# Two kinds of attention heads followed by a product-key expert layer

A Trainium2 kernel in Tile, and a series of changes to it. Each change is traced through the code, then its result is given.

The kernel projects most tokens with weights split into a high and a low float32r half, runs two kinds of attention heads, merges them under gates, and then applies a layer of 128 × 128 experts chosen by top-k product keys. Part of the tokens fetch their expert rows by indirect DMA, spread over the program by `gather_lane` and `due`. For the rest, `scatter()` writes gate totals into the DRAM tile `g_scr`, and the A, D, R and V items compute expert activations, multiply them by slabs of `g_scr` and accumulate the output in PSUM. The item loop runs in a manual schedule that fixes the order on four engines; in each pass it reads gates three items ahead, splits the next item's weights, advances the work list and then issues the matmuls. Tile derives the waits between engines from the order in which the code accesses each tile.

## The inputs

The reference program's inputs, by name, type and shape:

~~~text
x: float32 [1, 512, 2048]
meta_tokens: float32 [16, 2048]
norm_mix: float32 [1, 2048]
w_in: float32 [1, 2048, 7176]
b_forget: float32 [1, 8]
fox_q_gain: float32 [1, 128]
fox_k_gain: float32 [1, 128]
sb_out_gain: float32 [1, 1024]
fox_out_gain: float32 [1, 1024]
w_out: float32 [1, 2048, 2048]
norm_ffn: float32 [1, 2048]
peer_w_query: float32 [1, 2048, 2048]
peer_sub_keys: float32 [1, 8, 2, 128, 128]
peer_u: float32 [1, 16384, 2048]
peer_v: float32 [1, 16384, 2048]
~~~

## The kernel

This version passes the check below. Parts that the changes do not touch are left out, as marked.

~~~python
import math
from contextlib import ExitStack
import concourse.bass as bass
import concourse.tile as tile
from concourse import mybir
from concourse.masks import make_identity
from concourse._compat import with_exitstack
F32 = mybir.dt.float32
F32R = mybir.dt.float32r
BF16 = mybir.dt.bfloat16
I32 = mybir.dt.int32
U32 = mybir.dt.uint32
AF = mybir.ActivationFunctionType
OP = mybir.AluOpType
AX = mybir.AxisListType
PSUM = bass.MemoryType.PSUM
DRAM = bass.MemoryType.DRAM
P = 128
T = 512
NM = 16
S = T + NM
NE = 128
TE = NE - NM
TL = T - TE
D = 2048
KD = D // P
NH = 8
NTB = 4
B = TL // NTB
TOPK = 16
PH = 8
TD0 = 64
TD = TL - TD0
NDB = NTB - 1
BP = TD // NDB
BS = [0] + [TD0 + b * BP for b in range(NDB)]
NG = P // TD0
SL = P // NG
EPS = 1e-6
NEG = -1e30
H = D // 2
NAP = 10
GATES = 1
NS = 40
NT2 = 10
GRATE = 0.3
GRATE_Q = 0.0
WA = 1.3
JC = 16
LEAD = JC // 2 + 1
NSC = (4, 5)
AHEAD = 3
class Lanes:
    def __init__(self):
        self.q = {}
    def add(self, lane, gen, wait, m=False):
        self.q.setdefault(lane, []).append([gen, wait, m])
    def _step(self, lane):
        t = self.q[lane][0]
        try:
            t[1], t[2] = next(t[0])
        except StopIteration:
            self.q[lane].pop(0)
            return True
        return False
    def piece(self):
        m_used = False
        for lane in list(self.q):
            if not self.q[lane]:
                continue
            if self.q[lane][0][1] > 0:
                self.q[lane][0][1] -= 1
            while self.q[lane]:
                t = self.q[lane][0]
                if t[1] > 0 or (t[2] and m_used):
                    break
                m_used = m_used or t[2]
                self._step(lane)
    def catch_up(self, lane, n):
        while len(self.q.get(lane, ())) > n:
            self._step(lane)
    def drain(self, keep=()):
        while any(q for lane, q in self.q.items() if lane not in keep):
            for lane in list(self.q):
                if self.q[lane] and lane not in keep:
                    self._step(lane)
@with_exitstack
def hymba_peer(ctx: ExitStack, tc: tile.TileContext, xT, w_in, w_fl, b_fg, g_mix, g_q, g_k, g_merge,
               w_out, g_ffn, gf_row, w_q, keysT, uT, u, v, xe, out):
    nc = tc.nc
    def pool(name, bufs=1, **kw):
        return tc.tile_pool(name=name, bufs=bufs, **kw)
    cst = ctx.enter_context(pool("cst"))
    wp = ctx.enter_context(pool("wp", 3))
    rlx = ExitStack()
    rl = rlx.enter_context(pool("rl"))
    scr = ctx.enter_context(pool("scr", 1, space=DRAM))
    psZ = ctx.enter_context(pool("psZ", 2, space=PSUM))
    g_scr = scr.tile([P, P, TD], F32, name="g_scr")
    a_scr = scr.tile([P, P, TD], F32, name="a_scr")
    h_scr = scr.tile([TD0, D], F32, name="h_scr")
    kv_scr = scr.tile([16, 4, P, NE], F32, name="kv_scr")
    ht_scr = scr.tile([KD, P, TD], F32, name="ht_scr")
    nc.scalar.preload_act_table_set("natural_log_exp_and_others")
    ident = cst.tile([P, P], F32, name="ident")
    make_identity(nc, ident)
    identb = cst.tile([P, P], BF16, name="identb")
# ... lines 108 to 111 left out
    ones = cst.tile([P, P], F32, name="ones")
    nc.vector.memset(ones, 1.0)
    eps = cst.tile([P, 1], F32, name="eps")
    nc.vector.memset(eps, EPS)
    tmpc = tmpp.tile([P, P], F32, name="tmpc")
    nones = fc.tile([P, P], F32R, name="nones")
    nc.vector.memset(tmpc, -1.0)
    nc.vector.tensor_copy(nones, tmpc)
    ntri = fc.tile([P, P], F32R, name="ntri")
    tmpd = tmpp.tile([P, P], F32, name="tmpd")
# ... lines 122 to 124 left out
    msb = fc.tile([P, 2 * B], BF16, name="msb")
# ... lines 126 to 128 left out
    mfx = fc.tile([P, B], BF16, name="mfx")
    nc.gpsimd.memset(mfx, 0.0)
    nc.gpsimd.affine_select(mfx, mfx, pattern=[[-1, B]], compare_op=OP.is_ge, fill=NEG,
                            base=0, channel_multiplier=1)
    sel = fc.tile([NS, NH], F32R, name="sel")
    self32 = [tmpp.tile([NS, NH], F32, name=f"self{i}") for i in range(2)]
    for i in range(2):
        nc.vector.memset(self32[i], -1.0)
        nc.gpsimd.affine_select(self32[i], self32[i], pattern=[[-1, NH]], compare_op=OP.is_equal, fill=0.0,
                                base=-32 * i, channel_multiplier=1)
    nc.vector.tensor_tensor(sel, self32[0], self32[1], op=OP.add)
    iota16 = cst.tile([P, TOPK], F32, name="iota16")
    nc.gpsimd.iota(iota16, pattern=[[1, TOPK]], base=0, channel_multiplier=0,
                   allow_small_or_imprecise_dtypes=True)
    tcol = cst.tile([P, NDB], F32, name="tcol")
    nc.gpsimd.iota(tcol, pattern=[[BP, NDB]], base=0, channel_multiplier=1,
                   allow_small_or_imprecise_dtypes=True)
    zero = rl.tile([P, BP], F32, name="zero")
    nc.gpsimd.memset(zero, 0.0)
    tmp.close()
    gmix = cst.tile([P, KD], F32, name="gmix")
    gffn = cst.tile([P, KD], F32, name="gffn")
    gmer = cst.tile([P, KD], F32, name="gmer")
    gq = cst.tile([P, 1], F32, name="gq")
    gqs = cst.tile([P, 1], F32, name="gqs")
    scale = 1.0 / math.sqrt(P)
    gk = cst.tile([P, 1], F32, name="gk")
    bfg = cst.tile([NH, 1], F32, name="bfg")
    def rsqrt(pl, ss, n, shape, tag):
        r = slice(0, ss.shape[0])
        def tl(n):
            if callable(pl):
                return pl(shape, F32, n + tag)[r]
            return pl.tile(shape, F32, name=n + tag, tag=n, bufs=1)[r]
# ... lines 163 to 171 left out
        return y
    def split(hi, lo, src, lo_eng=None):
        nc.scalar.copy(hi, src)
        (lo_eng or nc.vector).tensor_tensor(lo, src, hi.bitcast(F32), op=OP.subtract)
    lanes = Lanes()
    ordered = {mybir.EngineType.PE, mybir.EngineType.Pool}
    stx = ExitStack()
# ... lines 179 to 182 left out
    def pj(name):
        return psF.tile([P, 512], F32, name=name, tag="pj", bufs=4)
    def pmisc(name):
        return psF.tile([P, 512], F32, name=name, tag="m", bufs=1)
    def project(wsrc, hh, hl, ranges, nm, lo_eng=None, ps=None, hfs=(0, 1)):
        ps = ps or [pj(f"pj_{nm}_{i}") for i in range(len(ranges))]
        for hf in hfs:
            wr = wp.tile([P, KD // 2, P], F32, name=f"wr_{nm}_{hf}", tag="wr", bufs=2)
            nc.sync.dma_start(wr, wsrc[:, hf * 8:hf * 8 + 8, :])
            for qd in range(2):
                wh = wp.tile([P, 4, P], F32R, name=f"wh_{nm}_{hf}{qd}", tag="wh", bufs=4)
                wl = wp.tile([P, 4, P], F32R, name=f"wl_{nm}_{hf}{qd}", tag="wl", bufs=4)
                split(wh, wl, wr[:, qd * 4:qd * 4 + 4, :], lo_eng)
                for kk in range(4):
                    k = hf * 8 + qd * 4 + kk
                    for n, (wt, ht) in enumerate(((wh, hh), (wh, hl), (wl, hh))):
                        for i, (lo, hi) in enumerate(ranges):
                            nc.tensor.matmul(ps[i][:, :hi - lo], wt[:, kk, :], ht[k][:, lo:hi],
                                             start=(k == 0 and n == 0), stop=(k == KD - 1 and n == 2))
                lanes.piece()
        return ps
    def pass3(ah, al, bh, bl):
        return ((ah, bh), (ah, bl), (al, bh))
    def topk(qp, nm, nb, n, scf, put):
        def tl(x, shape, dt=F32):
            return qp.tile([P] + shape, dt, name=f"{x}_{nm}", tag=x, bufs=1)[:n]
# ... lines 209 to 246 left out
        for p in range(2):
            oh = qp.tile([P, nb * TOPK, TOPK], F32, name=f"oh_{nm}{p}", tag="oh", bufs=1)[:n]
# ... lines 249 to 257 left out
    rstd = rl.tile([P, TL], F32, name="rstd")
    fcs = rl.tile([NS, S], F32R, name="fcs")
    nc.vector.memset(fcs.bitcast(F32), 0.0)
    fce = rl.tile([NH, 1], F32, name="fce")
    pe = ctx.enter_context(pool("pe", 1, side="right"))
    hbe = pe.tile([P, D], F32, name="hbe")
    acce = pe.tile([P, D], F32, name="acce")
    g0e = pe.tile([P, P], F32, name="g0e")
    dotse = pe.tile([P, P], F32, name="dotse")
    coefe = pe.tile([P, P], F32, name="coefe")
    idxe = pe.tile([P, P], I32, name="idxe")
# ... lines 269 to 271 left out
    flh = eb.tile([P, KD, NH], F32R, name="flh")
    fll = eb.tile([P, KD, NH], F32R, name="fll")
    rese = eb.tile([P, 3, P], F32, name="rese")
    ecx = ExitStack()
    ec = ecx.enter_context(pool("ec", 1, side="right"))
    mTe = ec.tile([P, KD, TE], F32, name="mTe")
    bhe = ec.tile([P, KD, TE], F32, name="bhe")
    rsm = ec.tile([P, 2], F32, name="rsm")
    eax = ExitStack()
    ea = eax.enter_context(pool("ea", 1, side="right"))
    hhe = ea.tile([P, KD, NE], F32, name="hhe")
    ssqe = ea.tile([P, NE], F32, name="ssqe")
    sse = ea.tile([P, 4], F32, name="sse")
    rce = ea.tile([P, 4], F32, name="rce")
    W = 4 * TE
    def te(shape, dtype, name):
        return ea.tile(shape, dtype, name=name, tag="te", bufs=8)
    def sm(shape, dtype, name):
        return ea.tile(shape, dtype, name=name, tag="sm", bufs=10)
    msbe = ea.tile([P, 4, TE], BF16, name="msbe")
# ... lines 292 to 294 left out
    mfxe = ea.tile([P, 4, NE], BF16, name="mfxe")
# ... lines 296 to 313 left out
    def project_e(src, hx, ps, m, k0=0, k1=KD):
        for kq in range(k0, k1, 4):
            wr = ec.tile([P, 4, 4, P], F32, name=f"wre_{ps.name}{kq}", tag="wre", bufs=5)
            nc.sync.dma_start(wr, src[:, :, kq:kq + 4, :].rearrange("c p k m -> p c k m"))
            for kk in range(4):
                k = kq + kk
                a = hx[:, k, :]
                nc.tensor.matmul(ps[:m].rearrange("p (c m) -> p c m", m=P), a[:, a.shape[-1] - m:], wr[:, :, kk, :],
                                 start=(k == k0), stop=(k == k1 - 1))
            lanes.piece()
        return ps
    def e_tiles(nm, g):
        return [ea.tile([P, 4, NE], F32R, name=f"e{nm}{x}{g}", tag=f"e{nm[1]}{x}", bufs=2) for x in "hl"]
    def keep(g, nm, hl):
        c = 4 * g + (8 if nm[0] == "f" else 0)
        for i, t in enumerate(hl):
            nc.sync.dma_start(kv_scr[c:c + 4, (0 if nm[1] == "k" else 2) + i].rearrange("c p m -> p c m"),
                              t.bitcast(F32))
# ... lines 332 to 360 left out
    def e_v(nm, g, ps):
        h, l = hl = e_tiles(nm, g)
        pv = ps.rearrange("p (h d) -> p h d", d=P)
        nc.scalar.activation(h, pv, AF.Copy, scale=rce[:, 0:1])
        nc.vector.scalar_tensor_tensor(l, pv, rce[:, 0:1], h.bitcast(F32), op0=OP.mult, op1=OP.subtract)
        keep(g, nm, hl)
        return hl
    def e_av(c0, wh, wl, v, sg=None):
        g = c0 // 4
        po = psF.tile([P, 512], F32, name=f"poe{g}", tag="o", bufs=1)
# ... lines 371 to 393 left out
    def e_sb(g, q, k, v):
        z = psZ.tile([P, 512], F32, name=f"ze{g}", tag="z")
# ... lines 396 to 420 left out
    def e_fox(g, q, k, v, sg):
        z = psZ.tile([P, 512], F32, name=f"zef{g}", tag="z")[:TE]
# ... lines 423 to 451 left out
    def e_scales():
        pm = pmisc("psse")
        nc.tensor.matmul(pm[:, :NE], ones, ssqe, start=True, stop=True)
        y = rsqrt(te, pm[:, :NE], D, [P, NE], "ne")
        nc.vector.tensor_copy(ssqe, y)
        pm = pmisc("ptse")
        nc.tensor.transpose(pm[:, :P], ssqe, ident)
        nc.tensor.transpose(pm[:TE, P:2 * P], ssqe[:, NM:], ident)
        nc.vector.tensor_copy(rce[:, 0:1], pm[:, 0:1])
        nc.vector.tensor_scalar(rce[:, 1:2], pm[:, 0:1], scale, None, op0=OP.mult)
        nc.vector.tensor_scalar(rce[:TE, 2:3], pm[:TE, P:P + 1], -1.0, None, op0=OP.mult)
    def log_gate(lo, hi, ps, rs, t):
        f = t([NH, hi - lo], F32, f"fb{lo}")
        a = t([NH, hi - lo], F32, f"fa{lo}")
# ... lines 466 to 479 left out
    flr = eb.tile([P, KD, NH], F32, name="flr")
# ... lines 481 to 485 left out
    for i, (nm, ct, g) in enumerate(late_loads):
# ... lines 487 to 503 left out
        else:
            ge = et[nm, g] = ea.tile([P, 512], F32, name=f"sge{g}", tag=f"sg{g}")
# ... lines 506 to 515 left out
    s2e = eb.tile([P, 4], F32, name="s2e")
    bigx = ExitStack()
    hh, hl = [], []
    def late_x(k):
        x = xl.tile([P, TL], F32, name=f"xr{k}", tag="x", bufs=3)
        nc.sync.dma_start(x, xT[:, k, NE:])
        sq = xl.tile([P, TL], F32, name=f"sq{k}", tag="sq", bufs=2)
# ... lines 523 to 527 left out
        xg = xl.tile([P, TL], F32, name=f"xg{k}", tag="xg", bufs=2)
        nc.vector.tensor_scalar(xg, x, gmix[:, k:k + 1], None, op0=OP.mult)
        a = big.tile([P, TL], F32R, name=f"hh{k}", tag="hh")
        b = big.tile([P, TL], F32R, name=f"hl{k}", tag="hl")
# ... lines 532 to 534 left out
    for x in range(2):
        for g in range(4):
# ... lines 537 to 543 left out
            jk = eb.tile([P, 512], F32, name=f"jk2{g}", tag="jk")
            nc.scalar.activation(jk[:TE], acce[:TE, c], AF.Square, accum_out=s2e[:TE, g:g + 1])
            def hg_t(g):
                pm = pmisc(f"phe{g}")
                for i in range(4):
                    o = (4 * g + i) * P
                    nc.tensor.transpose(pm[:, i * TE:i * TE + TE], hbe[:TE, o:o + P], ident[:TE, :TE])
                pv = pm[:, :W].rearrange("p (h t) -> p h t", t=TE)
                nc.scalar.copy(bhe[:, 4 * g:4 * g + 4, :], pv)
                return
                yield
# ... lines 555 to 557 left out
        if x == 0:
# ... lines 559 to 563 left out
            ssq = xl.tile([P, TL], F32, name="ssq")
    s1e = eb.tile([P, 1], F32, name="s1e")[:TE]
    nc.vector.reduce_sum(s1e, s2e[:TE], axis=AX.X)
    rc2 = rsqrt(eb, s1e, D, [P, 1], "e2")
    def e_score(g, ps):
        key = eb.tile([P, 4, P], F32, name=f"keye{g}", tag="key", bufs=2)
        nc.sync.dma_start(key, keysT[:, 4 * g:4 * g + 4, :])
        qn = eb.tile([P, 512], F32, name=f"qne{g}", tag="qn")
# ... lines 572 to 576 left out
        qt = eb.tile([P, W], F32, name=f"qte{g}", tag="jk")
        nc.scalar.copy(qt, pm[:, :W])
        yield 1, False
        z = psZ.tile([P, 512], F32, name=f"zse{g}", tag="z")
# ... lines 581 to 583 left out
        sc = eb.tile([P, 4, P], F32, name=f"sce{g}", tag="sce", bufs=2)
# ... lines 585 to 605 left out
    log_gate(NE, S, pf[:NH, :TL], rstd[:NH], lambda sh, dt, n: xl.tile(sh, dt, name=n, tag=n))
    xlx.close()
    def soft(pl, e, r2, n, nb, tag):
        es = pl.tile([P, 2, nb * PH], F32, name=f"es{tag}")[:n]
        ev = e.rearrange("p b (h k) -> p (b h) k", k=TOPK)
        nc.scalar.activation(e, r2, AF.Exp)
        nc.vector.reduce_sum(es[:, 0], ev, axis=AX.X)
        nc.vector.reciprocal(es[:, 1], es[:, 0])
        nc.vector.tensor_tensor(ev, ev, es[:, 1].unsqueeze(2).to_broadcast([n, nb * PH, TOPK]), op=OP.mult)
# ... lines 615 to 620 left out
    def orders(n):
        return [(x, b * TOPK + i) for b in range(n // TOPK) for x in range(2) for i in range(TOPK)]
# ... lines 623 to 625 left out
    def fetch(st, n):
        if n < len(order[st]):
            x, s = order[st][n]
            r = rows[st, n] = gt.tile([P, D], F32, name=f"gr{st}{x}_{s}", tag="gr")
            nc.gpsimd.indirect_dma_start(
                out=r, out_offset=None, in_=(u, v)[x],
                in_offset=bass.IndirectOffsetOnAxis(ap=sets[st][4][:, s:s + 1], axis=0))
# ... lines 633 to 652 left out
    def gather_lane():
        c = 0.0
        while early[0] < P * 2:
            c += rate[0]
            while c >= 1 and early[0] < P * 2:
                c -= 1
                consume("e", early[0])
                early[0] += 1
            yield 1, False
    lanes.add("G", gather_lane(), 1)
    held = ["G"]
    with ExitStack() as fctx:
        rawx = ExitStack()
        raw = rawx.enter_context(pool("raw", 16))
        ALL = [(0, TL)]
        raws = [None] * 16
        with ExitStack() as actx:
            at = actx.enter_context(pool("at", 2))
            def t2(shape, dtype, name):
                return at.tile(shape, dtype, name=name, tag="t2", bufs=NT2)
            ssg = [raw.tile([P, TL], F32, name=f"ssg{i}", tag="ssm", bufs=2) for i in range(2)]
            def qk_tiles(c):
                r = {}
                for nm, w in (("q", TL), ("k", S)):
                    r[nm + "h"] = at.tile([P, w], F32R, name=f"{nm}h{c}", tag=nm + "h")
                    r[nm + "l"] = at.tile([P, w], F32R, name=f"{nm}l{c}", tag=nm + "l")
                nc.sync.dma_start(r["kh"][:, :NE].bitcast(F32), kv_scr[c, 0])
                nc.sync.dma_start(r["kl"][:, :NE].bitcast(F32), kv_scr[c, 1])
                return r
            def v_natural(c, ps, vh, vl):
                vt = t2([P, TL], F32, f"vt{c}")
                nc.vector.tensor_tensor(vt, ps[0][:, :TL], rstd, op=OP.mult)
                def g():
                    pm = pmisc(f"pv{c}").rearrange("p (b d) -> p b d", d=P)
                    for b in range(4):
                        nc.tensor.transpose(pm[:B, b, :], vt[:, b * B:b * B + B], ident)
                    split(vh[:B, :4, :], vl[:B, :4, :], pm[:B])
                    return
                    yield
                return g()
            def v_tiles(c):
                lanes.catch_up("att", 1)
                r = [at.tile([P, 5, P], F32R, name=f"v{x}{c}", tag=f"v{x}") for x in "hl"]
                for i in range(2):
                    nc.sync.dma_start(r[i][:, 4, :].bitcast(F32), kv_scr[c, 2 + i])
                return r
            def finish_head(c, po):
                r = raw.tile([P, TL], F32, name=f"o{c}", tag="raw")
                raws[c] = r
                nc.scalar.copy(r, po[:, :TL])
                sg = ssg[c // 8]
                if c % 8 == 0:
                    nc.scalar.activation(sg, po[:, :TL], AF.Square)
                else:
                    sq = t2([P, TL], F32, f"osq{c}")
                    nc.scalar.activation(sq, po[:, :TL], AF.Square)
                    nc.vector.tensor_tensor(sg, sg, sq, op=OP.add)
            units = [(B, 4 * B, [(2, 0, 2 * B), (3, 2 * B, 2 * B)]), (B, 3 * B, [(1, 0, B)]),
                     (B, 4 * B, [(0, 0, 0)]), (NE, 4 * B, [(4, 0, 0)])]
            def sb_att(c, q, vh, vl):
                zs, sps, tops, sums, wts = {}, {}, {}, {}, {}
                po = []
                def zmm(ui):
                    rows, w, blks = units[ui]
                    z = zs[ui] = psZ.tile([P, 512], F32, name=f"z{c}_{ui}", tag="z")
# ... lines 718 to 739 left out
                def run_on(ui):
                    a, w = tops[ui], units[ui][1]
                    if ui == 0:
                        w = 2 * B
                        nc.vector.tensor_tensor(a[:B, :w], a[:B, :w], a[:B, w:2 * w], op=OP.add)
                    else:
                        pw = sums[ui - 1][2]
                        nc.vector.tensor_tensor(a[:B, w - pw:w], a[:B, w - pw:w], tops[ui - 1][:B, :pw], op=OP.add)
                    rh = t2([P, TL], F32R, f"rh{c}_{ui}")
                    rl = t2([P, TL], F32R, f"rl{c}_{ui}")
                    split(rh[:B, :w], rl[:B, :w], a[:B, :w])
                    sums[ui] = rh, rl, w
# ... lines 752 to 774 left out
                def av(ui):
                    rows, w, blks = units[ui]
                    if ui == 0:
                        po.append(psF.tile([P, 512], F32, name=f"po{c}", tag="o", bufs=1))
                    wh, wl = wts[ui]
                    for bi, (b, off, t0) in enumerate(blks):
                        n = TL - t0
                        for pi, (vv, ww) in enumerate(pass3(vh[:rows, b, :], vl[:rows, b, :], wh, wl)):
                            f = ui == 0 and bi == 0 and pi == 0
                            nc.tensor.matmul(po[0][:, t0:TL], vv, ww[:rows, off:off + n],
                                             start=f, stop=True, skip_group_check=not f)
# ... lines 786 to 831 left out
                def g():
                    pm = pmisc(f"pn{nm}{h}")[:, :TL]
                    for n, st in enumerate((sh, sl)):
                        nc.tensor.matmul(pm, nones, st, start=(n == 0), stop=(n == 1))
                    y = rsqrt(t2, pm, -P, [P, TL], f"{nm}{h}")
                    nc.vector.scalar_tensor_tensor(x, x, gn, y, op0=OP.mult, op1=OP.mult)
                    split(q[nm + "h"][:, off:], q[nm + "l"][:, off:], x)
                    return
                    yield
                return g()
            def fox_att(h, q, vh, vl):
                c = 8 + h
                pts = [[at.tile([P, TL - b * B], F32R, name=f"p{x}{c}{b}", tag=f"p{x}{b}", bufs=1)
# ... lines 845 to 847 left out
                def zmm(tb):
# ... lines 849 to 851 left out
                    for ri, (lo, hi) in enumerate(rngs):
                        z = psZ.tile([P, 512], F32, name=f"fz{c}{tb}{ri}", tag="z")[:B]
# ... lines 854 to 857 left out
                        nc.tensor.matmul(z[:, :hi - lo], sel[:, h:h + 1].to_broadcast([NS, B]), fcs[:, lo:hi],
                                         start=False, stop=True)
                        if hi == wd:
                            nc.tensor.matmul(z[:, hi - lo - B:hi - lo], identb[:B, :B], mfx[:B], start=False, stop=True,
                                             skip_group_check=True)
                    mx = at.tile([P, 4], F32, name=f"mx{c}{tb}", tag="mx", bufs=4)[:B]
                    for ri, (lo, hi) in enumerate(rngs):
                        nc.vector.reduce_max(mx[:, ri:ri + 1], zs[ri][:, :hi - lo], axis=AX.X)
                    if len(rngs) == 2:
                        nc.vector.tensor_tensor(mx[:, 0:1], mx[:, 0:1], mx[:, 1:2], op=OP.max)
                    nc.vector.tensor_scalar(mx[:, 2:3], mx[:, 0:1], -1.0, None, op0=OP.mult)
                    sm = at.tile([P, 4], F32, name=f"sm{c}{tb}", tag="sm", bufs=4)[:B]
                    pn = pns[tb] = at.tile([P, wd], F32, name=f"pn{c}{tb}", tag=f"pn{tb}", bufs=1)[:B]
                    for ri, (lo, hi) in enumerate(rngs):
                        nc.scalar.activation(pn[:, lo:hi], zs[ri][:, :hi - lo], AF.Exp, bias=mx[:, 2:3],
                                             accum_out=sm[:, ri:ri + 1])
                    if len(rngs) == 2:
                        nc.vector.tensor_tensor(sm[:, 0:1], sm[:, 0:1], sm[:, 1:2], op=OP.add)
                    nc.vector.reciprocal(sm[:, 2:3], sm[:, 0:1])
                    nc.vector.tensor_scalar(pn[:, :wd], pn[:, :wd], sm[:, 2:3], None, op0=OP.mult)
                def tr(tb):
                    pn = pns[tb]
                    pm = pmisc(f"pt{c}{tb}") if tb < 3 else psZ.tile([P, 512], F32, name=f"pt{c}{tb}", tag="z")
                    for b in range(tb + 1):
                        nc.tensor.transpose(pm[:B, b * B:b * B + B], pn[:, NE + b * B:NE + b * B + B],
                                            ident[:B, :B])
                    for b in range(tb + 1):
                        o = (tb - b) * B
                        split(pts[0][b][:B, o:o + B], pts[1][b][:B, o:o + B], pm[:B, b * B:b * B + B])
                zmm(0)
                zmm(1)
# ... lines 889 to 899 left out
                for tb in range(NTB):
                    nc.tensor.transpose(pm[:, tb * B:tb * B + B], pns[tb][:, :NE], ident[:B, :B])
                split(pmt[0], pmt[1], pm[:, :TL])
                yield 2, False
                po = psF.tile([P, 512], F32, name=f"po{c}", tag="o", bufs=1)
                for b in (4, 0, 1, 2, 3):
                    rows = NE if b == 4 else B
                    t0 = 0 if b == 4 else b * B
                    ph, pl_ = (pmt[0], pmt[1]) if b == 4 else (pts[0][b], pts[1][b])
                    for pi, (vv, ww) in enumerate(pass3(vh[:rows, b, :], vl[:rows, b, :], ph[:rows], pl_[:rows])):
                        f = b == 4 and pi == 0
                        nc.tensor.matmul(po[:, t0:TL], vv, ww, start=f, stop=True, skip_group_check=not f)
                finish_head(c, po)
            def fox_head(h):
                c = 8 + h
                q = qk_tiles(c)
                for nm, ct, gn in (("q", 24 + h, gqs), ("k", 32 + h, gk)):
                    ps = project(w_in[ct], hh, hl, ALL, f"f{nm}{h}")
                    lanes.add("misc", fox_norm(h, nm, ps, gn, q), 2 if h or nm == "k" else 4, True)
                ps = project(w_in[40 + h], hh, hl, ALL, f"fv{h}")
                vh, vl = v_tiles(c)
                lanes.add("misc", v_natural(c, ps, vh, vl), 1, True)
                lanes.add("att", fox_att(h, q, vh, vl), 1)
            def gate(h, ge):
                lo_eng = None
                mul_eng = nc.gpsimd if h < 2 else nc.vector
                ps = project(w_in[48 + h], hh, hl, ALL, f"fg{h}", lo_eng)
                nc.vector.tensor_tensor(ge, ps[0][:, :TL], rstd, op=OP.mult)
                nc.scalar.activation(ge, ge, AF.Exp, scale=-1.0)
                nc.vector.tensor_scalar(ge, ge, 1.0, None, op0=OP.add)
                nc.vector.reciprocal(ge, ge)
                mul_eng.tensor_tensor(raws[8 + h], raws[8 + h], ge, op=OP.mult)
            def clear(q):
                n = P // NH // 2
                nc.sync.dma_start(
                    g_scr[q * n:q * n + n].rearrange("j i t -> (j i t)").rearrange("(p m t) -> p m t", p=P, t=BP),
                    zero.unsqueeze(1).to_broadcast([P, n * NDB, BP]))
# ... lines 937 to 943 left out
            for h in range(4):
                gate(h, t2([P, TL], F32, f"ge{h}"))
            lanes.drain(held)
        pr = ctx.enter_context(pool("pr", 1, side="right"))
        hbn = pr.tile([P, D], F32, name="hbn")
        bh, bl = [], []
        with ExitStack() as mctx:
# ... lines 951 to 953 left out
            def merge(i):
                ps = psF.tile([P, 512], F32, name=f"pgs{i}", tag="o", bufs=1)
                nc.tensor.matmul(ps[:, :TL], ones, ssg[i], start=True, stop=True)
                rs = rsqrt(mt, ps[:, :TL], NH * P, [P, TL], f"g{i}")
                for h in range(NH):
                    c = i * 8 + h
                    m = mt.tile([P, TL], F32, name=f"mx{c}", tag="mx", bufs=2)
                    nc.vector.scalar_tensor_tensor(m, raws[c], gmer[:, c:c + 1], rs, op0=OP.mult, op1=OP.mult)
                    mh[c] = mg.tile([P, TL], F32R, name=f"mh{c}", tag="mh")
                    ml[c] = raw.tile([P, TL], F32R, name=f"ml{c}", tag="raw")
                    split(mh[c], ml[c], m)
                    yield 1, False
            lanes.add("mrg", merge(0), 0)
            for h in range(4, NH):
                gate(h, mt.tile([P, TL], F32, name=f"ge{h}", tag="ge"))
            lanes.drain(held)
            for _ in merge(1):
                pass
            ss2 = mt.tile([P, TL], F32, name="ss2", bufs=1)
            def residual(c, ps):
                x = mt.tile([P, TL], F32, name=f"xres{c}", tag="mx", bufs=2)
                nc.sync.dma_start(x, xT[:, c, NE:])
                r = mt.tile([P, TL], F32, name=f"h2_{c}", tag="h2")
                nc.vector.tensor_tensor(r, ps[0][:, :TL], x, op=OP.add)
                nc.sync.dma_start(ht_scr[c], r[:, TD0:])
                hg = mt.tile([P, TL], F32, name=f"hg{c}", tag="hg", bufs=1)
                nc.vector.tensor_scalar(hg, r, gffn[:, c:c + 1], None, op0=OP.mult)
                a = big.tile([P, TL], F32R, name=f"bh{c}", tag="hh")
                b = big.tile([P, TL], F32R, name=f"bl{c}", tag="hl")
                split(a, b, hg)
                bh.append(a)
                bl.append(b)
                if c == 0:
                    nc.scalar.activation(ss2, r, AF.Square)
                else:
                    sq = mt.tile([P, TL], F32, name=f"s2q{c}", tag="ge")
                    nc.scalar.activation(sq, r, AF.Square)
                    nc.vector.tensor_tensor(ss2, ss2, sq, op=OP.add)
                def g():
                    pm = pmisc(f"ph{c}")
                    nc.tensor.transpose(pm[:TD0, :P], r[:, :TD0], ident)
                    nc.tensor.transpose(pm[:TD0, P:2 * P], hg[:, :TD0], ident)
                    hn = mt.tile([P, P], F32, name=f"hn{c}", tag="hn")
                    nc.scalar.copy(hn[:TD0], pm[:TD0, :P])
                    nc.sync.dma_start(h_scr[:TD0, c * P:c * P + P], hn[:TD0])
                    nc.scalar.copy(hbn[:TD0, c * P:c * P + P], pm[:TD0, P:2 * P])
                    return
                    yield
# ... lines 1002 to 1011 left out
            ssf = big.tile([P, TL], F32, name="ssf", tag="ssf", bufs=1)
# ... lines 1013 to 1016 left out
        dh = [hbd.tile([P, TD], F32R, name=f"dh{k}") for k in range(KD)]
        dl = [hbd.tile([P, TD], F32R, name=f"dl{k}") for k in range(KD)]
        rtp = hbx.enter_context(pool("rtp", 1, side="right"))
        res = rtp.tile([P, NTB, 3, P], F32, name="res")
        with ExitStack() as qctx:
            qp = qctx.enter_context(pool("qp", 2))
            rcol = qp.tile([P, NTB], F32, name="rcol", bufs=1)
            def norm2():
                ps = psF.tile([P, 512], F32, name="ps2", tag="o", bufs=1)[:, :TL]
                nc.tensor.matmul(ps, ones, ssf, start=True, stop=True)
                rsf = rsqrt(lambda sh, dt, n: qp.tile(sh, dt, name=n, **(
# ... lines 1028 to 1037 left out
                for k in range(KD):
                    yield 3, False
                    x = qp.tile([P, TD], F32, name=f"hd{k}", tag="hd", bufs=1)
# ... lines 1041 to 1045 left out
            def score(c, qt, key, scs):
                z = psZ.tile([P, 512], F32, name=f"zs{c}", tag="z")
                for b in range(NTB):
                    nc.tensor.matmul(z[:BP, b * P:b * P + P], qt[:, BS[b]:BS[b] + BP], key, start=True, stop=True)
                sc = qp.tile([P, NTB, P], F32, name=f"sc{c}", tag="sc", bufs=4)
# ... lines 1051 to 1059 left out
            for h in range(PH):
                scs = []
                for p in range(2):
                    c = 2 * h + p
                    key = qp.tile([P, P], F32, name=f"key{c}", tag="key")
# ... lines 1065 to 1067 left out
                    qt = qp.tile([P, TL], F32, name=f"qt{c}", tag="qt", bufs=1)
                    nc.scalar.copy(qt, ps[0][:, :TL])
                    lanes.add("misc", score(c, qt, key, scs), 2)
            pa = [psZ.tile([P, 512], F32, name=f"pa{JC}", tag="z")]
# ... lines 1072 to 1076 left out
    acc = pa_.tile([P, D], F32, name="acc")
    nc.vector.memset(acc[TD0:], 0.0)
    nc.sync.dma_start(acc[:TD0], h_scr)
    g0, dots, coef = (pa_.tile([P, SL], F32, name=x) for x in ("g0", "dots", "coef"))
    idx0 = pa_.tile([P, SL], I32, name="idx0")
    idxt = pa_.tile([P, P], I32, name="idxt")
# ... lines 1083 to 1087 left out
    def due(n, hold=False):
        done[1] += n
        want = 0 if hold else min(nwork, int(nwork * done[1] / (0.975 * (WA * (P - NAP - GATES - 1) + 2 * P))))
        r = range(done[0], max(want, done[0]))
        done[0] = r.stop
        return [one(n) for n in r]
    def one(n):
        consume(*steps[n])
        return
        yield
    dn = ctx.enter_context(pool("dn", 2))
    gp = hbx.enter_context(pool("gp", 1, side="right"))
    ef = gp.tile([P, NTB, P], F32, name="ef")
    dst = gp.tile([P, NDB, P], I32, name="dst")
    tot = gp.tile([P, NDB, P], F32, name="tot")
    def act_out(j, ps, keep=False):
        g = dn.tile([P, TD], F32, name=f"ga{j}", tag="ga")
        nc.scalar.activation(g, ps[:, :TD], AF.Gelu)
        if keep:
            return g
        nc.sync.dma_start(a_scr[j], g)
    def gates():
        e = gp.tile([P, NTB, P], F32, name="e")
# ... lines 1111 to 1122 left out
    for j in range(JC + 1, JC + NAP):
        ps = psZ.tile([P, 512], F32, name=f"pa{j}", tag="z")
# ... lines 1125 to 1132 left out
    def scatter():
        def total(h, b, i):
            s, w = h * TOPK + i, (h + 1) * TOPK
            junk = gp.tile([P, P], F32, name=f"junk{h}{b}{i}", tag="junk")
            nc.vector.scalar_tensor_tensor(junk[:BP, :w], ef[:BP, b + 1, :w], ef[:BP, b + 1, s:s + 1],
                                           gts[:BP, b + 1, :w], op0=OP.is_equal, op1=OP.mult,
                                           accum_out=tot[:BP, b, s:s + 1])
        slots = [(b, i) for b in range(NDB) for i in range(TOPK)]
        for h in range(PH + 1):
            head = []
            for b, i in slots:
                if h < PH:
                    total(h, b, i)
                if h > 0:
                    s = (h - 1) * TOPK + i
                    w = nc.gpsimd.indirect_dma_start(
                        out=g_flat, out_offset=bass.IndirectOffsetOnAxis(ap=dst[:BP, b, s:s + 1], axis=0),
                        in_=tot[:BP, b, s:s + 1], in_offset=None)
                    for x in head:
                        tc.declare_no_dep(w.ins, x.ins, reason="the experts of one head differ")
                    head.append(w)
                yield
    items = [("A", j) for j in range(JC + NAP, P)] + [("D", j) for j in range(JC)]
    for c in range(P // JC):
        for x in range(2 * JC):
            half, jj = divmod(x, JC)
            if x % 2 == 0 and JC <= c * JC + x // 2 + LEAD < P:
                items.append(("R", c * JC + x // 2 + LEAD))
            items.append(("V", c * JC + jj, half))
    ga, gg, raw_w, cut, pp, po, ppool = {}, {}, {}, {}, {}, {}, {}
    count = [0, 0]
    def kind(t):
        return items[t][0] if 0 <= t < len(items) else ""
    def load_gates(t):
        if kind(t) not in ("R", "D"):
            return
        j = items[t][1]
        if kind(t) == "R":
            ga[j] = dn.tile([P, TD], F32, name=f"gb{j}", tag="gb", bufs=3)
            nc.sync.dma_start(ga[j], a_scr[j])
        gg[j] = dn.tile([P, TD], F32, name=f"gg{j}", tag="gg", bufs=3)
        nc.sync.dma_start(gg[j], g_scr[j])
    def load(t):
        if t >= len(items):
            return
        it = items[t]
        j = it[1]
        parts = [(f"u{x}", uT[j][:, x * 8:x * 8 + 8, :]) for x in range(2)] if it[0] != "V" else \
            [(f"v{it[2]}", v[j * P:j * P + P, it[2] * H:it[2] * H + H])]
        raw_w[it] = []
        for nm, src in parts:
            w = (wp, wx)[count[0] % 2].tile([P, KD // 2, P], F32, name=f"wr_{nm}_{j}", tag="wr", bufs=2)
            count[0] += 1
            nc.sync.dma_start(w if it[0] != "V" else w.rearrange("p a b -> p (a b)"), src)
            raw_w[it].append(w)
    def cut_up(it, lo_eng=None, work=()):
        r = []
        for n, w in enumerate(raw_w.pop(it)):
            wide = 8 if it[0] == "V" and "vp" in ppool else 4
            for x in range(0, 8, wide):
                pl_, bufs = (ppool["vp"], 2) if wide == 8 else (wp, 4)
                wh = pl_.tile([P, wide, P], F32R, name=f"wh_{it[0]}{n}{x}_{it[1]}", tag="wh", bufs=bufs)
                wl = pl_.tile([P, wide, P], F32R, name=f"wl_{it[0]}{n}{x}_{it[1]}", tag="wl", bufs=bufs)
                split(wh, wl, w[:, x:x + wide, :], lo_eng)
                r.append((wh, wl))
                if it[0] != "V":
                    for _ in range(-(-len(work) // (5 - len(r)))):
                        next(work.pop(0), None)
        cut[it] = r
    def mm_u(it):
        ps = ga[it[1]] = psZ.tile([P, 512], F32, name=f"pa{it[1]}", tag="z")
        w = cut.pop(it)
        for k in range(KD):
            wh, wl = w[k // 4]
            for n, (wt, ht) in enumerate(((wh, dh), (wh, dl), (wl, dh))):
                nc.tensor.matmul(ps[:, :TD], wt[:, k % 4, :], ht[k], start=(k == 0 and n == 0),
                                 stop=(k == KD - 1 and n == 2))
    def mm_v(it):
        j, half = it[1:]
        jj = j % JC
        if jj == 0:
            po["now"] = [psO.tile([P, 512], F32, name=f"pv{j}{half}{n}", tag=f"pv{n}") for n in range(6)] + \
                [psZ.tile([P, 512], F32, name=f"pv{j}{half}{n}", tag="z") for n in range(6, 8)]
        ph, pl_ = pp[j]
        w = cut.pop(it)
        for n in range(8):
            wide = 8 // len(w)
            vh, vl = (x[:, n % wide, :] for x in w[n // wide])
            for pi, (a, w_) in enumerate(((ph, vh), (pl_, vh), (ph, vl))):
                nc.tensor.matmul(po["now"][n][:, :TD], w_, a, start=(jj == 0 and pi == 0),
                                 stop=(jj == JC - 1 and pi == 2))
    def gated(j):
        g = ga.pop(j)
        nc.vector.tensor_tensor(g, g, gg.pop(j), op=OP.mult)
        ph = pq.tile([P, TD], F32R, name=f"ph{j}", tag="ph", bufs=2 * LEAD)
        nc.scalar.copy(ph, g)
        return g, ph
    def low(j, g, ph):
        pl_ = pq.tile([P, TD], F32R, name=f"pl{j}", tag="pl", bufs=2 * LEAD)
        nc.vector.tensor_tensor(pl_, g, ph.bitcast(F32), op=OP.subtract)
        pp[j] = ph, pl_
    def add_up(it):
        for n in range(8):
            a = accd[it[2] * 8 + n]
            nc.vector.tensor_tensor(a, a, po["now"][n][:, :TD], op=OP.add)
    def put_out(half):
        for n in range(2):
            for b in range(NDB):
                x = (n * NDB + b) % 6
                z = psO.tile([P, 512], F32, name=f"pt{half}{n}{b}", tag=f"pv{x}")
                for q in range(4):
                    nc.tensor.transpose(z[:BP, q * P:q * P + P],
                                        accd[half * 8 + n * 4 + q][:, b * BP:b * BP + BP], ident)
                o = ppool["vp"].tile([P, 512], F32, name=f"ot{half}{n}{b}", tag="ot", bufs=8)
                (nc.vector.tensor_copy if x % 2 else nc.scalar.copy)(o[:BP], z[:BP])
                lo = half * H + n * 512
                t0 = TE + TD0 + b * BP
                nc.sync.dma_start(out[t0:t0 + BP, lo:lo + 512], o[:BP])
    accd = []
    todo = [t for t, it in enumerate(items) if it[0] != "R"]
    nxt = dict(zip(todo, todo[1:] + [None]))
    rank = [sum(i[0] != "R" for i in items[:t]) for t in range(len(items))]
    fixed = {mybir.EngineType.PE, mybir.EngineType.DVE, mybir.EngineType.Activation, mybir.EngineType.SP}
    with tc.manual_schedule(engines=fixed):
        sc = scatter()
        loaded = 0
        for t in range(len(items) + 1):
            load_gates(t + 3)
            while t < len(items) and loaded < len(todo) and loaded <= rank[t] + AHEAD:
                load(todo[loaded])
                loaded += 1
            prev = items[t - 1] if t else ("",)
            turn = prev[0] == "V" and prev[1] % JC == JC - 1
            if turn:
                add_up(prev)
            if prev[0] == "A":
                act_out(prev[1], ga.pop(prev[1]))
            if prev[0] == "D":
                ga[prev[1]] = act_out(prev[1], ga.pop(prev[1]), True)
                low(prev[1], *gated(prev[1]))
            if t == 0:
                cut_up(items[0], nc.gpsimd)
            if t == GATES:
                gts = gates()
            work = []
            if kind(t) in ("A", "D") and t > GATES:
                work = due(WA) + [sc] * NSC[t % 2]
            elif kind(t) == "V":
                work = due(1, hold=items[t][1] % JC == JC - 1 and t < len(items) - JC)
            if nxt.get(t) is not None:
                cut_up(items[nxt[t]], nc.gpsimd if turn or kind(nxt[t]) == "V" and items[nxt[t]][1] % 4 == 2 else None, work)
            if kind(t) == "V" and items[t][1:] == (0, 0):
                hbx.close()
                vp = ppool["vp"] = ctx.enter_context(pool("vp", 1, side="right"))
            if kind(t) == "V" and items[t][1] < JC and items[t][1] % 4 == 0:
                for _ in range(2):
                    b = len(accd)
                    accd.append(vp.tile([P, TD], F32, name=f"accd{b}"))
                    nc.sync.dma_start(accd[b], ht_scr[b])
            if prev[0] == "R":
                g, ph = gated(prev[1])
            for x in work:
                next(x, None)
            if t < len(items):
                if done[0] == nwork and loaded == len(todo):
                    done[0] += 1
                    nc.sync.dma_start(out[:TE, :], acce[:TE])
# ... lines 1300 to 1303 left out
            if prev[0] == "R":
                low(prev[1], g, ph)
            if kind(t) in ("A", "D"):
                mm_u(items[t])
            elif kind(t) == "V":
                mm_v(items[t])
        for half in range(2):
            put_out(half)
def arrays_of(i):
    import numpy as np
# ... lines 1314 to 1336 left out
def kernel(**inputs):
    import numpy as np
    import concourse.bacc as bacc
    from concourse.bass_utils import run_bass_kernel_spmd
    arrays = arrays_of({n: np.asarray(x) for n, x in inputs.items()})
    nc = bacc.Bacc("TRN2", target_bir_lowering=False, num_devices=1)
    feeds, args = {}, {}
    for name, a in arrays.items():
        feeds[f"in_{name}_dram"] = a
        args[name] = nc.dram_tensor(f"in_{name}_dram", a.shape, mybir.dt.from_np(a.dtype),
                                    kind="ExternalInput").ap()
    args["out"] = nc.dram_tensor("out_0_dram", (T, D), F32, kind="ExternalOutput").ap()
# ... lines 1349 to 1353 left out
~~~

## The check

Each version is built for the chip and then run in the instruction-level simulator with its race detector on. The run must end, and the outputs must be finite and agree with the reference within bounds. A version can fail by a data race (a PSUM bank conflict among them), a semaphore race, a deadlock, NaN or inf, wrong values, a read of memory that it has not written, or a refusal by the build. The simulator fills memory that was never written with NaN and refuses most reads of bytes that still belong to an earlier tile. Tile gives a tile its slot at its first write; tiles of one tag take their slots in the order in which the code first writes them, while other ready work may be reordered; a deadlock over slots is found when the kernel is built.

## Change 1, to the kernel above

~~~diff
--- before.py
+++ after.py
@@ -48,7 +48,7 @@
 WA = 1.3
 JC = 16
 LEAD = JC // 2 + 1
-NSC = (4, 5)
+NSC = (4, 4)
 AHEAD = 3
 class Lanes:
     def __init__(self):
~~~

The change lowers the second entry of NSC, so odd-numbered A and D items advance the scatter generator four times instead of five. Two things are to be checked: whether every indirect write of scatter() into g_scr is issued before load_gates first reads g_scr for a D item, and whether the work lists still run sc to its end over all A and D items.

`items` opens with 102 A entries, t = 0 to 101, then 16 D entries, t = 102 to 117. `load_gates(t + 3)` stands at the top of a pass, so `g_scr[0]` is read at t = 99, ahead of that pass's work. Lists holding `[sc] * NSC[t % 2]` begin at t = 2, so 97 of them come earlier: 97 × 4 = 388 calls. scatter() yields once per slot, 9 × 48 = 432 times, and the last head's 48 writes fall in calls 385 to 432. Four of those are issued before the read and 44 are not. Each later D read gains four calls, so slabs 0 to 10 are all read too early.

Every list entry is advanced once, in cut_up or in `for x in work:`, and 116 lists give 464 calls. The generator therefore reaches its end, but after the reads. Tile keeps code order between a read and a later write, so nothing races: `gg[j]` holds the zeros of `clear` or an earlier head's total, and `gated` multiplies by wrong gates. The values stay finite and are wrong.

Verdict: it gives wrong values.

Result: the version gave wrong values.

~~~text
output 0 (1, 512, 2048): relative error 4.120e-02 (under 2e-2 is asked for); farthest at (0, 429, 365): -7.925627708435059 for 13.887818336486816
~~~

## Change 2, to the kernel above

~~~diff
--- before.py
+++ after.py
@@ -43,9 +43,9 @@
 GATES = 1
 NS = 40
 NT2 = 10
-GRATE = 0.3
+GRATE = 0.5
 GRATE_Q = 0.0
-WA = 1.3
+WA = 2.1
 JC = 16
 LEAD = JC // 2 + 1
 NSC = (4, 5)
@@ -189,17 +189,17 @@
         for hf in hfs:
             wr = wp.tile([P, KD // 2, P], F32, name=f"wr_{nm}_{hf}", tag="wr", bufs=2)
             nc.sync.dma_start(wr, wsrc[:, hf * 8:hf * 8 + 8, :])
-            for qd in range(2):
-                wh = wp.tile([P, 4, P], F32R, name=f"wh_{nm}_{hf}{qd}", tag="wh", bufs=4)
-                wl = wp.tile([P, 4, P], F32R, name=f"wl_{nm}_{hf}{qd}", tag="wl", bufs=4)
-                split(wh, wl, wr[:, qd * 4:qd * 4 + 4, :], lo_eng)
-                for kk in range(4):
-                    k = hf * 8 + qd * 4 + kk
-                    for n, (wt, ht) in enumerate(((wh, hh), (wh, hl), (wl, hh))):
-                        for i, (lo, hi) in enumerate(ranges):
-                            nc.tensor.matmul(ps[i][:, :hi - lo], wt[:, kk, :], ht[k][:, lo:hi],
-                                             start=(k == 0 and n == 0), stop=(k == KD - 1 and n == 2))
-                lanes.piece()
+            wh = wp.tile([P, 8, P], F32R, name=f"wh_{nm}_{hf}", tag="wh", bufs=2)
+            wl = wp.tile([P, 8, P], F32R, name=f"wl_{nm}_{hf}", tag="wl", bufs=2)
+            split(wh, wl, wr, nc.gpsimd if hf else lo_eng)
+            for kk in range(8):
+                k = hf * 8 + kk
+                for n, (wt, ht) in enumerate(((wh, hh), (wh, hl), (wl, hh))):
+                    for i, (lo, hi) in enumerate(ranges):
+                        nc.tensor.matmul(ps[i][:, :hi - lo], wt[:, kk, :], ht[k][:, lo:hi],
+                                         start=(k == 0 and n == 0), stop=(k == KD - 1 and n == 2))
+                if kk % 4 == 3:
+                    lanes.piece()
         return ps
     def pass3(ah, al, bh, bl):
         return ((ah, bh), (ah, bl), (al, bh))
@@ -921,7 +921,7 @@
                 lanes.add("misc", v_natural(c, ps, vh, vl), 1, True)
                 lanes.add("att", fox_att(h, q, vh, vl), 1)
             def gate(h, ge):
-                lo_eng = None
+                lo_eng = None if h < 3 else nc.gpsimd
                 mul_eng = nc.gpsimd if h < 2 else nc.vector
                 ps = project(w_in[48 + h], hh, hl, ALL, f"fg{h}", lo_eng)
                 nc.vector.tensor_tensor(ge, ps[0][:, :TL], rstd, op=OP.mult)
@@ -1188,24 +1188,21 @@
     def cut_up(it, lo_eng=None, work=()):
         r = []
         for n, w in enumerate(raw_w.pop(it)):
-            wide = 8 if it[0] == "V" and "vp" in ppool else 4
-            for x in range(0, 8, wide):
-                pl_, bufs = (ppool["vp"], 2) if wide == 8 else (wp, 4)
-                wh = pl_.tile([P, wide, P], F32R, name=f"wh_{it[0]}{n}{x}_{it[1]}", tag="wh", bufs=bufs)
-                wl = pl_.tile([P, wide, P], F32R, name=f"wl_{it[0]}{n}{x}_{it[1]}", tag="wl", bufs=bufs)
-                split(wh, wl, w[:, x:x + wide, :], lo_eng)
-                r.append((wh, wl))
-                if it[0] != "V":
-                    for _ in range(-(-len(work) // (5 - len(r)))):
-                        next(work.pop(0), None)
+            wh = wp.tile([P, 8, P], F32R, name=f"wh_{it[0]}{n}_{it[1]}", tag="wh", bufs=2)
+            wl = wp.tile([P, 8, P], F32R, name=f"wl_{it[0]}{n}_{it[1]}", tag="wl", bufs=2)
+            split(wh, wl, w, lo_eng)
+            r.append((wh, wl))
+            if it[0] != "V":
+                for _ in range(-(-len(work) // (3 - len(r)))):
+                    next(work.pop(0), None)
         cut[it] = r
     def mm_u(it):
         ps = ga[it[1]] = psZ.tile([P, 512], F32, name=f"pa{it[1]}", tag="z")
         w = cut.pop(it)
         for k in range(KD):
-            wh, wl = w[k // 4]
+            wh, wl = w[k // 8]
             for n, (wt, ht) in enumerate(((wh, dh), (wh, dl), (wl, dh))):
-                nc.tensor.matmul(ps[:, :TD], wt[:, k % 4, :], ht[k], start=(k == 0 and n == 0),
+                nc.tensor.matmul(ps[:, :TD], wt[:, k % 8, :], ht[k], start=(k == 0 and n == 0),
                                  stop=(k == KD - 1 and n == 2))
     def mm_v(it):
         j, half = it[1:]
@@ -1216,8 +1213,7 @@
         ph, pl_ = pp[j]
         w = cut.pop(it)
         for n in range(8):
-            wide = 8 // len(w)
-            vh, vl = (x[:, n % wide, :] for x in w[n // wide])
+            vh, vl = (x[:, n, :] for x in w[0])
             for pi, (a, w_) in enumerate(((ph, vh), (pl_, vh), (ph, vl))):
                 nc.tensor.matmul(po["now"][n][:, :TD], w_, a, start=(jj == 0 and pi == 0),
                                  stop=(jj == JC - 1 and pi == 2))
@@ -1243,7 +1239,7 @@
                 for q in range(4):
                     nc.tensor.transpose(z[:BP, q * P:q * P + P],
                                         accd[half * 8 + n * 4 + q][:, b * BP:b * BP + BP], ident)
-                o = ppool["vp"].tile([P, 512], F32, name=f"ot{half}{n}{b}", tag="ot", bufs=8)
+                o = ppool["vp"].tile([P, 512], F32, name=f"ot{half}{n}{b}", tag="ot", bufs=12)
                 (nc.vector.tensor_copy if x % 2 else nc.scalar.copy)(o[:BP], z[:BP])
                 lo = half * H + n * 512
                 t0 = TE + TD0 + b * BP
@@ -1280,7 +1276,7 @@
             elif kind(t) == "V":
                 work = due(1, hold=items[t][1] % JC == JC - 1 and t < len(items) - JC)
             if nxt.get(t) is not None:
-                cut_up(items[nxt[t]], nc.gpsimd if turn or kind(nxt[t]) == "V" and items[nxt[t]][1] % 4 == 2 else None, work)
+                cut_up(items[nxt[t]], nc.gpsimd if turn else None, work)
             if kind(t) == "V" and items[t][1:] == (0, 0):
                 hbx.close()
                 vp = ppool["vp"] = ctx.enter_context(pool("vp", 1, side="right"))
~~~

The change splits weights eight wide into two wh and wl slots, moves some low-half splits to or off GpSimd, raises GRATE and WA, and deepens tag "ot". Two things are to be checked: whether wh and wl slots free without a cycle when cut_up of the next item precedes mm_u, and whether mm_u and mm_v index the tiles cut_up appends.

An A or D item now appends two pairs, filling both wh and both wl slots, and cut_up of item t + 1 stands before `mm_u(items[t])`. Its first wh copy waits on ScalarE for the k = 0 to 7 matmuls of item t, the second for k = 8 to 15. Those matmuls need item t's own pairs, split one pass earlier, and a "z" slot of two, freed by the Gelu of item t - 2, which precedes the copy on ScalarE. PE waits for nothing behind the copy, nor behind the wl subtract that follows it on VectorE, so no circle closes. A V item takes one pair, so the next V uses the other slot, last read by matmuls already issued. In `project` each slot waits for matmuls that stand earlier in the code.

`raw_w` holds u0 and u1 for an A or D item, so `w[k // 8]` reaches indices 0 and 1, and `k % 8` stays inside eight slices. A V item has one tile, so `w[0]` with n = 0 to 7 names each slice once. With WA at 2.1, `want` is nwork from the 244th V, and the acce DMA needs `loaded == len(todo)`, first met at the 253rd. The work split pops half, then the rest, and scatter() still gets 49 × 4 + 48 × 5 = 436 calls before t = 99, against 432 yields.

Verdict: it passes the check.

Result: the version passed the check.

## Change 3, to the kernel above

~~~diff
--- before.py
+++ after.py
@@ -48,7 +48,7 @@
 WA = 1.3
 JC = 16
 LEAD = JC // 2 + 1
-NSC = (4, 5)
+NSC = (4, 4)
 AHEAD = 3
 class Lanes:
     def __init__(self):
@@ -921,7 +921,7 @@
                 lanes.add("misc", v_natural(c, ps, vh, vl), 1, True)
                 lanes.add("att", fox_att(h, q, vh, vl), 1)
             def gate(h, ge):
-                lo_eng = None
+                lo_eng = None if h < 3 else nc.gpsimd
                 mul_eng = nc.gpsimd if h < 2 else nc.vector
                 ps = project(w_in[48 + h], hh, hl, ALL, f"fg{h}", lo_eng)
                 nc.vector.tensor_tensor(ge, ps[0][:, :TL], rstd, op=OP.mult)
~~~

The change reduces odd-item scatter steps from five to four through NSC and gives the low-half splits of gate to GpSimd for h of three and above. Two things are to be checked: whether the GpSimd writes of wl in gate can proceed alongside the gathers of gather_lane, and whether scatter() has issued all its writes before load_gates first reads g_scr for a D item.

For h of three and above, split calls `nc.gpsimd.tensor_tensor` with `src` from "wr", `hi` from "wh" and `lo` in "wl", all SBUF tiles, so the skill's PSUM rule for GpSimd is met. A wl slot, one of four, is freed by matmuls on earlier pairs. `fetch` writes only an "gr" row from `(u, v)[x]`, so gathers and splits share an engine but no buffer, and both can proceed.

The first D item is t = 102, since 102 A items precede it, and `load_gates(t + 3)` reads its slab at t = 99 before that pass runs its list. Lists carry `sc` from t = 2, so passes 2 to 98 give 97 × 4 = 388 calls. The generator has 9 × 48 = 432 yields, and its final 48 calls issue the last head's writes, of which 44 still lie ahead. At D item m the count is 388 + 4m, short of 432 for m = 0 to 10. Tile holds each late write behind the read that stands earlier in the code, so `gg[j]` lacks those gates and eleven slabs enter the output wrongly weighted.

Verdict: it gives wrong values.

Result: the version gave wrong values.

~~~text
output 0 (1, 512, 2048): relative error 4.120e-02 (under 2e-2 is asked for); farthest at (0, 429, 365): -7.925627708435059 for 13.887788772583008
~~~

## Change 4, on top of change 2

~~~diff
--- before.py
+++ after.py
@@ -43,9 +43,9 @@
 GATES = 1
 NS = 40
 NT2 = 10
-GRATE = 0.5
+GRATE = 0.3
 GRATE_Q = 0.0
-WA = 2.1
+WA = 1.3
 JC = 16
 LEAD = JC // 2 + 1
 NSC = (4, 5)
~~~

The change returns GRATE to 0.3 and WA to 1.3 while keeping the eight-wide wh and wl splits. Two things are to be checked: whether the steps that gather_lane leaves undone are all issued by due before acce is sent to out, and whether the regrouped consume calls and the GpSimd splits in project can proceed without a cycle over the "gr", wh and wl slots.

The 102 A and 16 D items give 116 lists with `due(WA)`, adding 1.3 × 116 = 150.8, and each of 256 V items adds one. The divisor is 0.975 × 406.8 = 396.63, so `want` becomes nwork at the 246th V. The last `hold` falls on the 240th V, and the acce DMA waits for `loaded == len(todo)`, reached at rank 370, the 253rd V, after that pass's work has run. All steps are issued by then, and Tile orders the DMA behind them.

In project the wh and wl tiles take two slots each, so each split waits for the matmuls of the tile two back, which PE issues earlier. GpSimd writes wl for hf 1 from SBUF operands, and PE meets that wl only after the hf 0 matmuls. `fetch` writes a "gr" row and names neither wh nor wl, and gather_lane places whole consume calls, in rising `early[0]`, at `lanes.piece()`. Neither chain waits on the other's later entries. scatter() keeps 436 calls against 432 before the first D read.

Verdict: it passes the check.

Result: the version passed the check.

## Change 5, on top of change 4

~~~diff
--- before.py
+++ after.py
@@ -48,7 +48,7 @@
 WA = 1.3
 JC = 16
 LEAD = JC // 2 + 1
-NSC = (4, 5)
+NSC = (4, 4)
 AHEAD = 3
 class Lanes:
     def __init__(self):
~~~

The change lowers the odd-item entry of NSC from five to four in the version with eight-wide splits and the lower GRATE and WA. Two things are to be checked: whether cut_up and the trailing loop over work together advance sc by every listed step, and whether scatter() issues its last write to g_scr before the first D item's read of g_scr in load_gates.

An A or D item gives cut_up two raw tiles. After the first pair it pops half the entries, rounded up, after the second all that remain. When the next item is a V, cut_up pops none and `for x in work:` advances each. So every listed `sc` is advanced exactly once in its own pass, four per list, and the 116 lists from t = 2 to t = 117 hold 464 calls for 432 yields.

`load_gates(t + 3)` opens the pass, and the first D item is t = 102, so `g_scr[0]` is read at t = 99 behind the lists of t = 2 to 98 alone: 97 × 4 = 388 calls. Calls 385 to 432 carry the last head's writes, ordered by block b; four have been issued. The D read for slab m follows 388 + 4m calls, which reaches 432 only at m = 11. Slabs 0 to 10 are fetched with writes outstanding, and Tile keeps those writes behind the read. `gated` then multiplies by zeros from `clear` or an earlier head's total, so the sums that reach `out` are wrong, block b = 2 missing most.

Verdict: it gives wrong values.

Result: the version gave wrong values.

~~~text
output 0 (1, 512, 2048): relative error 4.120e-02 (under 2e-2 is asked for); farthest at (0, 429, 365): -7.925629138946533 for 13.887788772583008
~~~
